# A change to a kernel

A Trainium2 kernel in Tile. Each change is traced through the code before it is run; then its result is given, and at the end why.

## The inputs

From the reference program:

~~~python
D_MODEL = 1024
BATCH = 1
SEQ = 256
DEPTH = 2
ATTN_HEADS = 16
HEAD_DIM = 64
ATTN_WIDTH = ATTN_HEADS * HEAD_DIM
IDX_HEADS = 8
IDX_DIM = 64
IDX_SCALE = (IDX_HEADS ** -0.5) * (IDX_DIM ** -0.5)
TOPK_MAX = 256
Q_BLOCK = 128
ROPE_THETA = 10000.0
D_INNER = 2 * D_MODEL
SSM_HEAD_DIM = 64
SSM_HEADS = D_INNER // SSM_HEAD_DIM
SSM_GROUPS = 4
HEADS_PER_GROUP = SSM_HEADS // SSM_GROUPS
D_STATE = 128
SSM_CONV = 4
SSM_CHUNK = 256
XBC_WIDTH = D_INNER + 2 * SSM_GROUPS * D_STATE
D_FF = 2816
FFN_CONV = 3
EPS = 1e-6
SPLITS = (ATTN_WIDTH, ATTN_WIDTH, ATTN_WIDTH, IDX_HEADS * IDX_DIM, IDX_DIM, IDX_HEADS,
          D_INNER, XBC_WIDTH, SSM_HEADS, D_MODEL, D_MODEL)
IN_WIDTH = sum(SPLITS)
SPLIT_POINTS = tuple(int(v) for v in np.cumsum(SPLITS)[:-1])
MLA_HEADS = 8
MLA_NOPE = 64
MLA_ROPE = 32
MLA_QK = MLA_NOPE + MLA_ROPE
MLA_V = 64
MLA_Q_RANK = 384
MLA_KV_RANK = 256
ROPE_BASE = 10000.0
GLA_HEADS = 4
GLA_DK = 64
GLA_DV = 128
GLA_GATE_RANK = 16
GLA_TAU = 16.0
def setup_inputs(seed=0):
    out = dict(first_inputs(seed))
    for name, value in second_inputs(seed + 1).items():
        if name != "x":
            out[name + "_2"] = value
    return out
def setup_inputs(seed=0):
    import zlib
    import numpy as np
    out = dict(_drawn_inputs(seed))
    spreads = {}
    factors = {'q_norm_g': 6.884,
     'k_norm_g': 6.712,
     'ssm_conv_b': 8.0,
     'd_skip': 3.078,
     'ffn_conv_b': 8.0,
     'norm1_g_2': 3.066,
     'mla_q_norm_g_2': 8.0,
     'mla_kv_norm_g_2': 8.0,
     'mla_q_head_g_2': 8.0,
     'mla_k_head_g_2': 8.0,
     'gla_b_gate_2': 3.114,
     'gla_out_g_2': 6.472,
     's5_lam_re_2': 64.0,
     's5_lam_im_2': 24.192,
     's5_b_re_2': 33.864,
     's5_b_im_2': 34.128,
     's5_c_re_2': 34.016,
     's5_c_im_2': 34.672,
     's5_log_dt_2': 25.488,
     's5_b_glu_2': 62.724,
     'gate_b_2': 8.0,
     'norm2_g_2': 4.225}
    for name, (base, spread) in spreads.items():
        noise = np.random.default_rng([zlib.crc32(name.encode()), seed]).standard_normal(out[name].shape)
        drawn = base * np.exp(spread * noise) if base else spread * noise
        out[name] = __import__('jax').numpy.asarray(drawn.astype(out[name].dtype))
    for name, factor in factors.items():
        out[name] = (out[name] * factor).astype(out[name].dtype)
    return out
~~~

## The kernel

This version passes the check below. Parts that the changes do not touch are left out, as marked.

~~~python
import math
from contextlib import ExitStack
import numpy as np
import concourse.bass as bass
import concourse.tile as tile
from concourse import mybir
from concourse._compat import with_exitstack
import concourse._compat as _compat
def _quiet(msg, *args, **kwargs):
    pass
_compat.warn_once_per_call_stack = _quiet
# ... lines 12 to 17 stand in the diff
AX = mybir.AxisListType
EPS = 1e-6
RSQRT_BITS = 0x5F3759DF
T = 256
# ... lines 22 to 33 left out
SP = 1024
# ... lines 35 to 41 left out
EARLY = (0, 4)
def weight_plan():
    plan = []
# ... lines 45 to 112 left out
        for hf in range(2):
# ... lines 114 to 134 left out
def place(plan):
    out, stream, pos, col, parts = [], [], None, SP, 0
    for s in plan:
        if s[0] == "ada":
            out.append(None)
            stream.append(s)
            continue
        if col + s[4] > SP:
            pos, col = len(stream), 0
            stream.append(("w", parts))
            parts += 1
# ... lines 146 to 152 stand in the diff
def small_params(inp):
    items = []
    def add(key, a):
        items.append((key, a))
# ... lines 157 to 179 left out
    at, n = {}, 0
    for key, a in items:
        at[key] = (n, a.shape[1])
        n += a.shape[1]
    return at, np.ascontiguousarray(np.concatenate([a for _, a in items], axis=1))
def constants():
    p = np.arange(128)
    items = {}
# ... lines 188 to 191 left out
    items["blk64"] = ((p[None, :] >= p[:, None]) & (p[None, :] // 64 == p[:, None] // 64)).astype(np.float32)
    e = np.arange(0, 64, 2, dtype=np.float32) / np.float32(64)
    inv = np.float32(1) / (10000.0 ** e.astype(np.float64)).astype(np.float32)
    items["inv"] = np.broadcast_to(inv, (128, 32)).astype(np.float32)
    e2 = -np.arange(0, 32, 2, dtype=np.float32) / np.float32(32)
    inv2 = (10000.0 ** e2.astype(np.float64)).astype(np.float32)
# ... lines 198 to 204 stand in the diff
        n += a.shape[1]
    return at, np.ascontiguousarray(np.concatenate(list(items.values()), axis=1).astype(np.float32))
def lay_out(inp):
    inp = {k: np.asarray(v) for k, v in inp.items()}
    arr = {}
    plan = weight_plan()
    places, stream = place(plan)
# ... lines 212 to 218 left out
    for s, at in zip(plan, places):
# ... lines 220 to 234 left out
    for l in range(2):
        lre, lim = inp["s5_lam_re_2"][l].T, inp["s5_lam_im_2"][l].T
        ldt = np.broadcast_to(inp["s5_log_dt_2"][l][None, :], (64, 32))
        bre = inp["s5_b_re_2"][l].transpose(1, 0, 2).reshape(64, 512)
        bim = inp["s5_b_im_2"][l].transpose(1, 0, 2).reshape(64, 512)
        cre = inp["s5_c_re_2"][l].transpose(2, 0, 1).reshape(64, 512)
        cim = inp["s5_c_im_2"][l].transpose(2, 0, 1).reshape(64, 512)
        top = np.concatenate([lre, lim, ldt, bre, bim, cre, cim], axis=1)
# ... lines 243 to 252 stand in the diff
        self.h, self.l, self.per = hi, lo, per
    def hi(self, k):
# ... lines 255 to 260 stand in the diff
    V, S, G, PE, SY = nc.vector, nc.scalar, nc.gpsimd, nc.tensor, nc.sync
    cpool = ctx.enter_context(tc.tile_pool(name="cpool", bufs=1))
    wpool = ctx.enter_context(tc.tile_pool(name="wpool", bufs=1))
    slots = ctx.enter_context(tc.tile_pool(name="slots", bufs=1))
    tmp = ctx.enter_context(tc.tile_pool(name="tmp", bufs=1))
# ... lines 266 to 271 stand in the diff
    PDN = 2
    LATE = 6
# ... lines 274 to 276 left out
    NTH = 2
# ... lines 278 to 289 left out
    S.dma_start(cact, bass.AP(tensor=a["c"].tensor, offset=a["c"].offset, ap=[[0, 128], [1, 1024]]))
# ... lines 291 to 299 left out
    def C(key):
        o, n = cst_at[key]
        return cst[:, o:o + n]
    def P(key, j=None):
        o, n = pp_at[key]
        return pp[:, o:o + n] if j is None else pp[:, o + j:o + j + 1]
    ident = C("ident")
    def slot(dt=F32, name="s4"):
        return slots.tile([128, 4, 256], dt, name=name, tag="s4", bufs=NSLOT)
    def fill(name):
        return slots.tile([128, 4, 256], F32, name=name, tag="fill", bufs=NFILL)
    def t256(name="t256", dt=F32):
        return tmp.tile([128, 256], dt, name=name, tag="t256", bufs=N256)
    def t512(name="t512", dt=F32):
        return tmp.tile([128, 512], dt, name=name, tag="t512", bufs=N512)
    def t384(name):
        return tmp.tile([128, 384], F32, name=name, tag="t384", bufs=N384)
    def tiny(n, name="tiny"):
        return tmp.tile([128, n], F32, name=name, tag=f"tiny{n}", bufs={24: 1, 16: 4, 64: 1}.get(n, 8))
# ... lines 319 to 322 left out
    plan = weight_plan()
    places, stream = place(plan)
    AHEAD = 3
    NRAW = 5
    NHI = 4
# ... lines 328 to 334 stand in the diff
        until[i] = wpos[k + AHEAD] if k + AHEAD < len(wpos) else len(stream) - 1
    first_use = {}
    for s, at in zip(plan, places):
        if at is not None:
            first_use.setdefault(at[0], s[0])
    def make(i):
        raw = wpool.tile([128, SP], F32, name="raw", tag="raw", bufs=NRAW)
        what = stream[i]
        with tc.high_priority(offset=PRIO):
            if what[0] == "w":
                st["load"] = SY.dma_start(raw, a["w"][what[1]]).ins
                hi = wpool.tile([128, SP], F32R, name="whi", tag="whi", bufs=NHI)
                lo = wpool.tile([128, SP], F32R, name="wlo", tag="wlo", bufs=NLO)
                S.activation(hi, raw, AF.Copy)
                name = first_use[i]
                eng = V if name in SHARE and what[1] % SHARE[name] == 0 else G
                eng.tensor_tensor(lo, raw, hi, OP.subtract)
                split[i] = (hi, lo)
            else:
                ada_part(raw, what[1], what[2])
# ... lines 355 to 360 stand in the diff
    def weight(n, name):
        while plan[st["at"]][0] == "ada":
            st["at"] += 1
        i = st["at"]
# ... lines 365 to 371 stand in the diff
        st["last"] = (pos, col, n)
        return hi[:, col:col + n], lo[:, col:col + n]
    def lin_t(name, src, kts, m=128, parts=(128,), n=T):
        ps = pmm()
# ... lines 376 to 385 left out
    def joined(at):
        pos, col, n = at[0]
# ... lines 388 to 390 left out
        hi, lo = split[pos]
# ... lines 392 to 400 left out
        ps = [pmm(), pmm()]
# ... lines 402 to 413 left out
    def to_hl(dst, k, src, bias=None, scale=None, eng=None):
# ... lines 415 to 428 left out
        for _ in range(3):
# ... lines 430 to 437 left out
    def add_squares(ps, sq, first, last, col=0):
# ... lines 439 to 441 left out
    def sumsq(tiles, ps=None, col=0):
        ps = px() if ps is None else ps
# ... lines 444 to 448 left out
    def spread(r, ps, col=0):
# ... lines 450 to 454 left out
    def xt(j):
        return X[j // 4][:, j % 4, :]
    class Norm:
        def __init__(self, gcol=None, shift=None, late=0):
            self.ps, self.gcol = px(), gcol
            self.acc = tmp.tile([128, T], F32, name="nacc", tag="nacc", bufs=1)
            self.done, self.late, self.shift = 0, late, shift
            if shift is None:
                self.xg = None if gcol is None else new_hl(8, "xg")
            elif not late:
                self.room()
        def room(self):
            room = [[slot(dt, "xg").rearrange("p a b -> p (a b)")[:, :3 * (T + 2)].rearrange(
                "p (a b) -> p a b", a=3) for dt in (F32R, F32R)] for _ in range(3)]
            self.xg = HL([x for x, _ in room], [x for _, x in room], 3)
            for i, (x, y) in enumerate(room):
                n = min(3, 8 - 3 * i)
                s_ = self.shift[:, 3 * i:3 * i + n, None].to_broadcast([128, n, 2])
                S.activation(x[:, :n, T:], s_, AF.Copy)
                V.tensor_tensor(y[:, :n, T:], s_, x[:, :n, T:], OP.subtract)
        def add(self, j):
            sq = t256("sq") if j else self.acc
            S.activation(sq, xt(j), AF.Square)
            if 0 < j < 7:
                V.tensor_tensor(self.acc, self.acc, sq, OP.add)
            if j >= 6:
                add_squares(self.ps, self.acc if j == 6 else sq, j == 6, j == 7)
            if self.late and j == self.late:
                self.room()
            if self.gcol is not None and j >= self.late:
                for k in range(self.done, j + 1):
                    g = self.gcol[:, k:k + 1]
                    hi = self.xg.hi(k)[:, :T]
                    S.activation(hi, xt(k), AF.Identity, scale=g)
                    V.scalar_tensor_tensor(self.xg.lo(k)[:, :T], xt(k), g, hi, OP.mult, OP.subtract)
                self.done = j + 1
        def close(self):
            self.v = mean_eps(self.ps[:, :2], 2, D)
            self.r = tmp.tile([128, T], F32, name="nr", tag="nr", bufs=1)
            S.activation(self.r, spread(rsqrt(self.v, 2), px()), AF.Copy)
        def tile(self, h, j, gcol, shift=None):
            v = t256("nv")
            V.scalar_tensor_tensor(v, xt(j), gcol[:, j:j + 1], self.r, OP.mult, OP.mult)
            to_hl(h, j, v, None if shift is None else shift[:, j:j + 1])
# ... lines 499 to 509 left out
        S.activation(cs, scratch, AF.Sin, bias=hpi, scale=-1.0)
    def log1pexp_neg(x, y, mk):
        e, z, z2 = mk("e"), mk("z"), mk("z2")
        S.activation(e, x, AF.Abs)
        S.activation(e, e, AF.Exp, scale=-1.0)
# ... lines 515 to 520 left out
            V.scalar_tensor_tensor(y, y, LOG1P[k], z2, OP.add, OP.mult)
# ... lines 522 to 527 stand in the diff
    cth = slot(name="cth").rearrange("p a b -> p (a b)")
    S.activation(cth, cact, AF.Tanh, scale=0.5)
# ... lines 530 to 532 left out
    def ada_part(w, l, col):
# ... lines 534 to 537 left out
        at = col % 8 * 2 + col // 8
# ... lines 539 to 549 left out
    def ada_done(l, cols):
        if cols[0] < 16:
            V.tensor_reduce(mods[l][:, cols[0]:cols[-1] + 1:cols.step], seg[l][:, cols[0]:cols[-1] + 1:cols.step],
# ... lines 553 to 565 stand in the diff
    S.dma_start(posi, a["pos"])
# ... lines 567 to 645 left out
    def scale1(l, ks):
        cs = slice(ks[0], ks[-1] + 1)
# ... lines 648 to 650 left out
    def block1(l):
        nx = norms.pop()
        with tc.high_priority(offset=0 if l else 2 * PRIO):
            nx.close()
        g1, s1 = gmod[l][:, 0:8], modb[l][:, 0:8]
        if l:
            first = [lin_t("w_in", nx.xg, range(8), n=T + 2) for _ in range(EARLY[l])]
        h = new_hl(8, "h")
        ga, gm = [fill("ga"), fill("ga")], [fill("gm"), fill("gm")]
        for k in range(8):
# ... lines 661 to 663 left out
            elif k < EARLY[l]:
                sc, u = tiny(1, "sc"), t256("upre")
                S.activation(sc, first[k][:, T:T + 1], AF.Copy, scale=0.5)
# ... lines 667 to 672 stand in the diff
        for k in range(8):
            PE.matmul(ps[:104, :T], wm[k][0], h.hi(k), start=k == 0, stop=False)
            PE.matmul(ps[:104, :T], wm[k][0], h.lo(k), start=False, stop=False)
            PE.matmul(ps[:104, :T], wm[k][1], h.hi(k), start=False, stop=k == 7)
            for p_ in pn:
# ... lines 678 to 689 left out
        for nm, hf in (("q", 1), ("k", 0), ("k", 1)):
# ... lines 691 to 727 left out
        bias = {}
        for t in (1, 0):
# ... lines 730 to 733 left out
            sc = tmp.tile([128, nk], F32, name="bias", tag=f"bias{t}", bufs=1)
# ... lines 735 to 746 left out
            for r in range(8):
                m8 = tiny(8, "m8")
                V.max(m8, sc)
                V.match_replace(sc, m8, sc, SENT)
# ... lines 751 to 756 stand in the diff
            tb = gain_tables(rows, gofs, rcos, rsin, 32, "tb" + nm)
            TT[nm] = [slot(name=nm + "T"), slot(name=nm + "T")]
            for t in range(2):
                r = rs[nm][:, t * 16:(t + 1) * 16]
                xr = slot(name=nm + "r").rearrange("p a b -> p (a b)")
# ... lines 762 to 764 left out
                V.tensor_tensor(x3, x3, r[:, :, None].to_broadcast([128, 16, 64]), OP.mult)
                for q in range(2):
                    transpose_to(TT[nm][q][:, :, t * 128:(t + 1) * 128],
# ... lines 768 to 773 stand in the diff
            for s in range(1, taps):
                V.scalar_tensor_tensor(dst[:, s:], ps[:, :T - s], w(taps - 1 - s), dst[:, s:], OP.mult, OP.add)
        def silu2(u):
            th = tmp.tile([128, 256], F32, name="th", tag="th", bufs=NTH)
            S.activation(th, u, AF.Tanh, scale=0.5)
            V.scalar_tensor_tensor(u, th, 1.0, u, OP.add, OP.mult)
        for gs in (ga, gm):
            for j in range(EARLY[l] if gs is ga else 0, 8):
                pg = lin_t("w_in", h, range(8))
                S.activation(gs[j // 4][:, j % 4, :], pg[:, :T], AF.Tanh, scale=0.5)
        cbms = []
        for g in range(4):
# ... lines 786 to 792 left out
            pc = px()
# ... lines 794 to 800 left out
        for hf in range(2):
# ... lines 802 to 804 left out
        ys = [None] * 4
        att = attention(range(0, 16, 4), qT, kT, 0.125, lambda t: bias[t],
                        lambda t, hh: vN[t][:, hh * 64:hh * 64 + 64], o)
        for n in range(16):
# ... lines 809 to 811 left out
            if j == 0:
                ys[g] = slot(name="xs")
            ps = lin_t("w_in", h, range(8))
            conv(ps[:, :T], "c", n, 4, ys[g][:, j, :])
# ... lines 816 to 821 stand in the diff
            for half in range(2):
                csb = slot(name="csb")
                with tc.issue_after(st["load"]):
                    SY.dma_start(csb, bass.AP(tensor=csd.tensor, offset=csd.offset + g * 2048 + half * 1024,
# ... lines 826 to 846 left out
        def attn_out(n):
            for _ in range(n):
                j = next(outs)
                pa = lin_t("w_attn_o", o, range(8))
# ... lines 851 to 854 left out
        for g in range(4):
            cs_now, cs_next = cs_next, load_cs(g + 1) if g < 3 else None
            xs, cbm, zs, xdt = ys[g], cbms[g], slot(name="zs"), xdt_next
            for pair in range(4):
# ... lines 859 to 882 left out
                pz = lin_t("w_in", h, range(8))
# ... lines 884 to 890 left out
            if g < 3:
# ... lines 892 to 897 stand in the diff
            gg = gm[j // 4][:, j % 4, :]
            V.scalar_tensor_tensor(gg, gg, 1.0, pa[:, :T], OP.add, OP.mult)
            V.tensor_tensor(gg, gg, ga[j // 4][:, j % 4, :], OP.add)
            to_hl(mx, j, gg, scale=0.5)
# ... lines 902 to 904 left out
        V.scalar_tensor_tensor(g2, modb[l][:, 32:40], 1.0, P(("n2", l)), OP.add, OP.mult)
        nx = Norm(g2, s2)
        for j in range(8):
# ... lines 908 to 913 stand in the diff
        h2 = new_hl(8, "h")
        us = []
        for j in range(8):
            if j < 4:
                sc, u = tiny(1, "sc"), t256("upre")
# ... lines 919 to 944 left out
        for j in range(8):
            ps = lin_t("w_down", f, range(22))
            V.scalar_tensor_tensor(xt(j), ps[:, :T], modb[l][:, 40 + j:41 + j], xt(j), OP.mult, OP.add)
            nx.add(j)
            for _ in range(PDN):
# ... lines 950 to 955 stand in the diff
        SY.dma_start(lam[:, 0:96], a["s5"][l][:, 0:96])
        b12, cc = flat(fill("s5b")), flat(slot(name="s5c"))
        SY.dma_start(b12, a["s5"][l][:, 96:1120])
        SY.dma_start(cc, a["s5"][l][:, 1120:2144])
        lre, lim, ldt = lam[:, 0:32], lam[:, 32:64], lam[:, 64:96]
# ... lines 961 to 964 left out
        k32 = lambda: small[:, next(nsm), :]
        step, re, im, th, lr = k32(), k32(), k32(), k32(), k32()
        S.activation(step, ldt, AF.Exp)
        V.tensor_scalar(lr, lre, -1e-4, None, OP.min)
# ... lines 969 to 984 stand in the diff
        V.tensor_tensor(pr, pr, mg, OP.mult)
        V.tensor_tensor(pi, pi, mg, OP.mult)
        yield
        den, c1, c2, t1, lm = k32(), k32(), k32(), k32(), k32()
        lbr, lbi = v3(pr)[:, :, 1], v3(pi)[:, :, 1]
# ... lines 990 to 1002 left out
        cA, cB, v2 = k32(), k32(), k32()
# ... lines 1004 to 1011 left out
        b3 = g16(bbar)
        V.tensor_tensor(b3, b1, bb(c1, 16), OP.mult)
        V.tensor_tensor(g16(tt), b2, bb(v2, 16), OP.mult)
        V.tensor_tensor(bbar, bbar, tt, OP.add)
        S.activation(uu[0:64], pr[0:64], AF.Copy)
        S.activation(uu[64:128], pi[64:128], AF.Copy, scale=-1.0)
# ... lines 1018 to 1080 stand in the diff
            wa, wb, wc, we = (c64(t512("w" + i)) for i in "abce")
            V.tensor_tensor(wa, w3[:, :, 0:64], bl3[:, 0], OP.mult)
            V.tensor_tensor(wb, w3[:, :, 64:128], bl3[:, 1], OP.mult)
            V.tensor_tensor(wc, w3[:, :, 0:64], bl3[:, 1], OP.mult)
# ... lines 1085 to 1162 stand in the diff
        flat = lambda x: x.rearrange("p a b -> p (a b)")
        nx = norms.pop()
        nx.close()
        ve = tiny(2, "ve")
# ... lines 1167 to 1175 left out
        misc = t256("misc2")
        V.tensor_tensor(misc[:48], ps_m[:48, :T], nx.r[:48], OP.mult)
# ... lines 1178 to 1183 stand in the diff
            sumsq([lat[nm][:, j, :] for j in range(n)], ps, 2 * i)
        for i, (nm, n, key, width) in enumerate(sums):
            V.scalar_tensor_tensor(v[:, 2 * i:2 * i + 2], ps[:, 2 * i:2 * i + 2], 1.0 / width, ve, OP.mult, OP.add)
        r4 = rsqrt(v, 4)
        for i, (nm, n, key, width) in enumerate(sums):
            c, r = lat[nm], spread(r4[:, 2 * i:2 * i + 2], px())
            lat[nm] = new_hl(n, nm)
            for j in range(n):
                v = t256("cv")
                V.scalar_tensor_tensor(v, c[:, j, :], P((key, l), j), r, OP.mult, OP.mult)
                to_hl(lat[nm], j, v)
# ... lines 1195 to 1211 stand in the diff
        vs = flat(slot(name="mv")).rearrange("p (f t h d) -> p f t h d", f=2, t=2, d=64)
        for hf in range(2):
            qn, kn = flat(slot(name="mq")), flat(slot(name="mk"))
            src.append({"q": [qn[:, t * 384:(t + 1) * 384] for t in range(2)],
# ... lines 1216 to 1225 left out
        pa = px()
# ... lines 1227 to 1231 left out
        for j in range(2):
            S.activation(la[:, j * 256:(j + 1) * 256], pa[:, j * 256:(j + 1) * 256], AF.Identity,
                         bias=P(("bg", l), j))
# ... lines 1235 to 1245 left out
        S.activation(en, bc, AF.Exp, scale=-1.0)
# ... lines 1247 to 1252 left out
        for t, p_ in enumerate(lin_n(w, h, range(8), 512)):
# ... lines 1254 to 1269 left out
        ob, oa = new_hl(4, "ob"), new_hl(4, "oa")
# ... lines 1271 to 1307 left out
        for n in range(24):
# ... lines 1309 to 1313 left out
            if j == 0:
                gates[br] = [slot(name="gate") for _ in range(2)]
            ps = lin_t(w, h, range(8))
            S.activation(gates[br][j // 4][:, j % 4, :], ps[:, :T], AF.Tanh,
# ... lines 1318 to 1323 stand in the diff
                gg = gates[br][j // 4][:, j % 4, :]
                V.scalar_tensor_tensor(gg, gg, 1.0, ps[:, :T], OP.add, OP.mult)
                if br != 1:
                    g0 = gates[1][j // 4][:, j % 4, :]
                    V.tensor_tensor(g0, g0, gg, OP.add)
# ... lines 1329 to 1332 left out
        for _ in steps:
# ... lines 1334 to 1339 left out
        oc = new_hl(4, "oc")
        bgh = tiny(4, "bgh")
        V.tensor_scalar(bgh, P(("bglu", l)), 0.5, None, OP.mult)
        for j in range(4):
            ps = lin_t("s5_w_glu_2", yhl, range(4))
            t = t256("oc")
# ... lines 1346 to 1351 stand in the diff
        for j in range(8):
# ... lines 1353 to 1358 stand in the diff
        for j in range(8):
            nx.tile(h2, j, nx.gcol)
        f = new_hl(32, "f")
        for q in range(32):
            v = t256("fv")
# ... lines 1364 to 1369 left out
        if l == 0:
            nx = Norm(P(("m1", 1)))
            norms.append(nx)
        for j in range(8):
            ps = lin_t("w_ff2_2", f, range(32))
# ... lines 1375 to 1380 stand in the diff
        for t in range(2):
# ... lines 1382 to 1406 left out
        for hh in range(4):
# ... lines 1408 to 1410 left out
            rs = slice(64 * q, 64 * q + 64)
# ... lines 1412 to 1420 left out
        for j in range(2):
            po = px()
            for q in range(2):
                hh, c0 = 2 * j + q, q * 256
                for t in range(2):
                    PE.matmul(po[:, c0 + t * 128:c0 + (t + 1) * 128], gvN[t][:, hh * 128:(hh + 1) * 128],
                              am[q][:, j * 256 + t * 128:j * 256 + (t + 1) * 128], start=True, stop=False,
                              skip_group_check=True)
                    for n in range(max(1, 2 * t), 2 * t + 2):
                        PE.matmul(po[:, c0 + n * 64:c0 + (n + 1) * 64], sp[hh][:, n - 1, :],
                                  gqf[:, j * 256 + n * 64:j * 256 + (n + 1) * 64], start=False, stop=True,
                                  skip_group_check=True)
# ... lines 1433 to 1440 left out
        for j in range(2):
            pr = px()
            for q in range(2):
                spread(r[:, 4 * j + 2 * q:4 * j + 2 * q + 2], pr, col=q * 256)
            oo = oos[j]
            V.scalar_tensor_tensor(oo, oo, P(("og", l), 0), pr, OP.mult, OP.mult)
            V.tensor_tensor(oo, oo, gr[:, 2 * j:2 * j + 2, :].rearrange("p a b -> p (a b)"), OP.mult)
# ... lines 1448 to 1457 stand in the diff
            on = ons[t][:, 2 * q:2 * q + 2, :].rearrange("p a b -> p (a b)")
            transpose_to(on.rearrange("p (a c) -> p a c", c=128),
                         [X[q][:, j, t * 128:(t + 1) * 128] for j in range(4)], 128, 128)
            (S if t else SY).dma_start(out[0, t * 128:(t + 1) * 128, q * 512:(q + 1) * 512], on)
def kernel(**inputs):
# ... lines 1463 to 1466 left out
    pp_at, _ = small_params({k: np.asarray(v) for k, v in inputs.items()})
    cst_at, _ = constants()
# ... lines 1469 to 1477 left out
~~~

## The check

Each version is built for the chip and then run in the instruction-level simulator with its race detector on. The run must end, and the outputs must be finite and agree with the reference within bounds. A version can fail by a data race, a semaphore race, a deadlock, NaN or inf, wrong values, a read of memory that it has not written, or a refusal by the build. The simulator fills memory that was never written with NaN and refuses most reads of bytes that still belong to an earlier tile. Tile gives a tile its slot at its first write; tiles of one tag take their slots in the order in which the code first writes them, while other ready work may be reordered; a deadlock over slots is found when the kernel is built.

## Change 1, to the kernel above

~~~diff
--- before.py
+++ after.py
@@ -12,6 +12,7 @@
 _compat.log.warn_once_per_call_stack = _quiet
 F32 = mybir.dt.float32
 F32R = mybir.dt.float32r
+BF16 = mybir.dt.bfloat16
 I32 = mybir.dt.int32
 AF = mybir.ActivationFunctionType
 OP = mybir.AluOpType
@@ -146,7 +147,7 @@
         out.append((pos, col))
         col += s[4]
     return out, stream
-S5_PERM = np.arange(512).reshape(4, 8, 16).transpose(0, 2, 1).reshape(-1)
+S5_PERM = np.arange(512).reshape(4, 4, 2, 16).transpose(0, 2, 3, 1).reshape(-1)
 def _cols(a):
     a = np.asarray(a).reshape(-1, 128)
     return np.ascontiguousarray(a.T)
@@ -198,7 +199,7 @@
     ang = np.arange(T, dtype=np.float32)[:, None] * inv2[None, :]
     cs = np.stack([np.cos(ang.astype(np.float64)), np.sin(ang.astype(np.float64))]).astype(np.float32)
     items["rope2"] = cs.reshape(2, 2, 128, 16).transpose(2, 0, 1, 3).reshape(128, 64)
-    items["bval"] = np.broadcast_to(np.arange(32, dtype=np.float32), (128, 32))
+    items["bval"] = np.broadcast_to(np.arange(64, dtype=np.float32), (128, 64))
     at, n = {}, 0
     for k, a in items.items():
         at[k] = (n, a.shape[1])
@@ -243,10 +244,9 @@
         bot = np.concatenate([lre, lim, ldt, bim, bre, cre, cim], axis=1)
         s5.append(np.concatenate([top, bot], axis=0))
     arr["s5"] = np.ascontiguousarray(np.stack(s5))
-    sb = [np.stack([inp[n][l].transpose(2, 0, 1).reshape(16, 4, 512) for n in ("s5_b_re_2", "s5_b_im_2")], axis=2)
-          for l in range(2)]
-    sb = np.stack(sb).transpose(0, 2, 1, 3, 4).reshape(2, 4, 1, 16, 1024)
-    arr["s5b"] = np.ascontiguousarray(np.broadcast_to(sb, (2, 4, 8, 16, 1024))).reshape(2, 4, 128, 1024)
+    sb = np.stack([inp[n].reshape(2, 2, 8, 2, 64, 16) for n in ("s5_b_re_2", "s5_b_im_2")])
+    sb = sb.transpose(1, 2, 4, 6, 0, 3, 5).reshape(2, 2, 2, 1, 16, 1024)
+    arr["s5b"] = np.ascontiguousarray(np.broadcast_to(sb, (2, 2, 2, 4, 16, 1024))).reshape(2, 2, 128, 1024)
     return arr
 class HL:
     def __init__(self, hi, lo, per=4):
@@ -255,6 +255,8 @@
         return self.h[k // self.per][:, k % self.per, :]
     def lo(self, k):
         return self.l[k // self.per][:, k % self.per, :]
+TAP = None
+STAGES = None
 @with_exitstack
 def program(ctx: ExitStack, tc: tile.TileContext, a, out, pp_at, cst_at):
     nc = tc.nc
@@ -266,6 +268,9 @@
     ps_mm = ctx.enter_context(tc.tile_pool(name="psmm", bufs=1, space=bass.MemoryType.PSUM))
     ps_x = ctx.enter_context(tc.tile_pool(name="psx", bufs=1, space=bass.MemoryType.PSUM))
     dram = ctx.enter_context(tc.tile_pool(name="dram", bufs=1, space=bass.MemoryType.DRAM))
+    def tap(name, ap):
+        if TAP is not None:
+            TAP(nc, name, ap)
     NSLOT = 21
     NFILL = 4
     PUP = 4
@@ -328,7 +333,7 @@
     NLO = 3
     PRIO = 1500
     split = {}
-    st = {"at": 0, "made": 0}
+    st = {"at": 0, "made": 0, "first": 0, "end": len(stream)}
     until = {}
     wpos = [i for i, x in enumerate(stream) if x[0] == "w"]
     for k, i in enumerate(wpos):
@@ -355,6 +360,8 @@
     def need_ada(l, cols):
         for i, x in enumerate(stream):
             if x[0] == "ada" and x[1] == l and x[2] in cols:
+                if i < st["first"]:
+                    make(i)
                 while st["made"] <= i:
                     make(st["made"])
                     st["made"] += 1
@@ -365,7 +372,7 @@
         assert plan[i][0] == name and plan[i][4] == n, (plan[i], name, n)
         pos, col = places[i]
         st["at"] += 1
-        while st["made"] <= min(until[pos], len(stream) - 1):
+        while st["made"] <= min(until[pos], st["end"] - 1):
             make(st["made"])
             st["made"] += 1
         hi, lo = split[pos]
@@ -522,6 +529,7 @@
         V.scalar_tensor_tensor(y, y, LOG1P[0], z, OP.add, OP.mult)
     def transpose_to(dst, srcs, m, ncol):
         ps = px()
+        w = 512 // len(srcs) if len(srcs) > 4 else 128
         for j, s in enumerate(srcs):
             PE.transpose(ps[:m, j * ncol:(j + 1) * ncol], s, ident[:ncol, :ncol])
         S.activation(dst, ps[:m, :len(srcs) * ncol].rearrange("p (j c) -> p j c", c=ncol), AF.Copy)
@@ -553,13 +561,14 @@
                             AX.X, OP.add)
         pick = lambda x: x[:, cols[0]:cols[-1] + 1:cols.step]
         V.tensor_tensor(pick(modb[l]), pick(mods[l]), pick(P(("b_ada", l))), OP.add)
+    stages = STAGES or ["b10", "b11", "b20", "b21"]
     with tc.high_priority(offset=2 * PRIO):
         for t in range(2):
             xf = xns[t]
             for q in range(2):
                 transpose_to(X[q][:, :, t * 128:(t + 1) * 128],
                              [xf[:, (q * 4 + j) * 128:(q * 4 + j + 1) * 128] for j in range(4)], 128, 128)
-        norms = [Norm()]
+        norms = [Norm(P(("m1", int(stages[0][2]))) if stages[0][1] == "2" else None)]
         for j in range(8):
             norms[0].add(j)
     posi = cpool.tile([128, 2], I32, name="posi")
@@ -667,6 +676,7 @@
                 V.tensor_tensor(u, first[k][:, :T], nx.r, OP.mult)
                 S.activation(ga[k // 4][:, k % 4, :], u, AF.Tanh, bias=sc, scale=0.5)
             nx.tile(h, k, g1, s1)
+        tap(f"h1_{l}", [h.hi(k) for k in range(8)])
         rows = load_rows(l * 320, 128)
         wm = [joined([(weight(n, "w_in"), st["last"])[1] for n in (32, 64, 8)]) for _ in range(8)]
         ps, pn = px(), [[pmm(), pmm()] for _ in range(2)]
@@ -751,6 +761,7 @@
             V.tensor_scalar(sc, sc, SPLIT_AT, NEG, OP.is_gt, OP.mult)
             V.tensor_tensor(sc, sc, cz, OP.min)
             bias[t] = sc
+            tap(f"bias{t}_{l}", [bias[t]])
         TT = {}
         rs = {nm: rsqrt(mean_eps(ss[nm], 32, 64), 32) for nm in "qk"}
         for nm, gofs in (("q", 0), ("k", 64)):
@@ -768,6 +779,7 @@
                                  [xr[:, (q * 4 + j) * 128:(q * 4 + j + 1) * 128] for j in range(4)], 128, 128)
         qT = lambda hh: TT["q"][hh // 8][64 * (hh % 2):64 * (hh % 2) + 64, (hh // 2) % 4, :]
         kT = lambda hh: TT["k"][hh // 8][64 * (hh % 2):64 * (hh % 2) + 64, (hh // 2) % 4, :]
+        tap(f"qT_{l}", [TT["q"][j // 4][:, j % 4, :] for j in range(8)])
         def conv(ps, kind, j, taps, dst):
             w = lambda i: P((kind + "w", l, i), j)
             S.activation(dst, ps, AF.Identity, bias=P((kind + "b", l), j), scale=w(taps - 1))
@@ -816,6 +828,7 @@
             silu2(ys[g][:, j, :])
         for _ in att:
             pass
+        tap(f"oat_{l}", [o.hi(k) for k in range(8)])
         y = HL([], [])
         def load_cs(g):
             out = []
@@ -892,6 +905,7 @@
                 xdt_next = ssm_head(g + 1)
         ssm_norm(3)
         attn_out(sum(ATTN_O[4]))
+        tap(f"y_{l}", [ys[k // 4][:, k % 4, :] for k in range(16)])
         mx = new_hl(8, "mx")
         for j in range(8):
             pa = lin_t("w_ssm_o", y, range(16))
@@ -908,6 +922,7 @@
             ps = lin_t("w_out", mx, range(8))
             V.scalar_tensor_tensor(xt(j), ps[:, :T], modb[l][:, 16 + j:17 + j], xt(j), OP.mult, OP.add)
             nx.add(j)
+        tap(f"xm_{l}", [xt(k) for k in range(8)])
         f = new_hl(22, "f")
         nx.close()
         first = [lin_t("w_up", nx.xg, range(8), n=T + 2) for _ in range(4)]
@@ -950,6 +965,7 @@
                 next(prep, None)
         for _ in prep:
             pass
+        tap(f"xf_{l}", [xt(k) for k in range(8)])
     def s5_prep(l):
         flat = lambda x: x.rearrange("p a b -> p (a b)")
         lam = flat(slot(name="s5lam"))
@@ -969,16 +985,14 @@
         V.tensor_tensor(re, lr, step, OP.mult)
         V.tensor_tensor(im, lim, step, OP.mult)
         reduce_angle(th, im, lambda n: tiny(32, n))
-        pa, pb, pc = flat(fill("s5pa")), flat(fill("s5pb")), flat(slot(name="s5pc"))
-        part = lambda x, i: x[:, i * 288:(i + 1) * 288]
-        pr, pi, mg = part(pa, 0), part(pa, 1), part(pa, 2)
-        an, nn, ab = part(pb, 0), part(pb, 1), part(pb, 2)
-        uu, vv = part(pc, 0), part(pc, 1)
-        v3 = lambda x: x.rearrange("p (g d) -> p g d", d=9)
+        pw = flat(fill("s5pw"))
+        pr, pi, mg, an, nn, ab = (pw[:, i * 160:(i + 1) * 160] for i in range(6))
+        uu, vv = lam[:, 640:800], lam[:, 800:960]
+        v3 = lambda x: x.rearrange("p (g d) -> p g d", d=5)
         bb = lambda x, n: x[:, :, None].to_broadcast([128, x.shape[1], n])
-        dval = C("bval")[:, 0:9][:, None, :].to_broadcast([128, 32, 9])
-        V.tensor_tensor(v3(an), dval, bb(th, 9), OP.mult)
-        V.tensor_tensor(v3(mg), dval, bb(re, 9), OP.mult)
+        dval = C("bval")[:, 0:5][:, None, :].to_broadcast([128, 32, 5])
+        V.tensor_tensor(v3(an), dval, bb(th, 5), OP.mult)
+        V.tensor_tensor(v3(mg), dval, bb(re, 5), OP.mult)
         S.activation(mg, mg, AF.Exp)
         reduce_angle(an, an, lambda n: nn)
         sincos(pi, pr, an, ab)
@@ -1018,63 +1032,62 @@
         S.activation(vv[0:64], pi[0:64], AF.Copy)
         S.activation(vv[64:128], pr[64:128], AF.Copy)
         yield
-        gc, gt = t256("gc"), t256("gt")
-        g8 = lambda x: x.rearrange("p (k d g) -> p k g d", d=8, k=2)
-        v4 = lambda x: v3(x)[:, :, 1:9].rearrange("p (k g) d -> p k g d", k=2)
-        b4 = lambda x: x.rearrange("p (k g) -> p k g", k=2)[:, :, :, None].to_broadcast([128, 2, 16, 8])
-        V.tensor_tensor(g8(gc), v4(pr), b4(cA), OP.mult)
-        V.tensor_tensor(g8(gt), v4(pi), b4(cB), OP.mult)
+        gc, gt = t256("gc")[:, :128], t256("gt")[:, :128]
+        g4 = lambda x: x.rearrange("p (d g) -> p g d", d=4)
+        v4 = lambda x: v3(x)[:, :, 1:5]
+        b4 = lambda x: x[:, :, None].to_broadcast([128, 32, 4])
+        V.tensor_tensor(g4(gc), v4(pr), b4(cA), OP.mult)
+        V.tensor_tensor(g4(gt), v4(pi), b4(cB), OP.mult)
         V.tensor_tensor(gc, gc, gt, OP.add)
-        gd = dram.tile([2, 128, 128], F32, name=f"gd{l}")
-        gs_ = t256("gs")
+        gd = dram.tile([128, 128], F32, name=f"gd{l}")
+        gs_ = t256("gs")[:, :128]
         pg = px()
-        for k in range(2):
-            PE.transpose(pg[:, k * 128:(k + 1) * 128], gc[:, k * 128:(k + 1) * 128], ident)
-        S.activation(gs_, pg[:, :256], AF.Copy)
-        for k in range(2):
-            SY.dma_start(gd[k], gs_[:, k * 128:(k + 1) * 128])
-        ph, r8 = k32(), k32()
-        V.tensor_scalar(ph, th, 8.0, None, OP.mult)
+        PE.transpose(pg[:, :128], gc, ident)
+        S.activation(gs_, pg[:, :128], AF.Copy)
+        SY.dma_start(gd, gs_)
+        ph, r4 = k32(), k32()
+        V.tensor_scalar(ph, th, 4.0, None, OP.mult)
         reduce_angle(ph, ph, lambda n: tiny(32, n))
-        S.activation(r8, re, AF.Exp, scale=8.0)
+        S.activation(r4, re, AF.Exp, scale=4.0)
         yield
-        kd = dram.tile([16, 32, 240], F32, name=f"kd{l}")
-        wd = dram.tile([4, 128, 1024], F32, name=f"wd{l}")
-        dpd = dram.tile([4, 128, 1024], F32, name=f"dpd{l}")
-        phd = dram.tile([4, 128, 768], F32, name=f"phd{l}")
-        s5_ready[l] = (kd, wd, dpd, phd)
-        zt = fill("s5z")[:16].rearrange("p a b -> p (a b)")[:, :896].rearrange("p (g c) -> p g c", g=8)
+        kd = dram.tile([16, 32, 112], F32, name=f"kd{l}")
+        wd = dram.tile([2, 128, 1024], F32, name=f"wd{l}")
+        dpd = dram.tile([2, 128, 1024], F32, name=f"dpd{l}")
+        phd = dram.tile([4, 128, 1024], F32, name=f"phd{l}")
+        rd = dram.tile([128, 32], F32, name=f"rd{l}")
+        s5_ready[l] = (kd, wd, dpd, phd, rd)
+        SY.dma_start(rd, r4)
+        zt = t512("s5z")[:16, :384].rearrange("p (g c) -> p g c", g=8)
         G.memset(zt, 0.0)
         for q in range(4):
-            SY.dma_start(kd[:, q * 8:(q + 1) * 8, 0:112], zt)
-        b32 = lambda x: x.rearrange("p (g b) -> p g b", b=32)
-        for q in range(4):
-            gs = slice(q * 8, (q + 1) * 8)
-            g8d = lambda x: flat(x).rearrange("p (g d c) -> p g d c", g=8, d=8)
+            SY.dma_start(kd[:, q * 8:(q + 1) * 8, 0:48], zt)
+        for k in range(2):
+            gs = slice(k * 16, (k + 1) * 16)
+            g8d = lambda x: flat(x).rearrange("p (g d c) -> p g d c", g=16, d=4)
             dp, dt_ = g8d(fill("dp")), g8d(fill("dpt"))
-            cb = lambda x: x[:, gs][:, :, None, :].to_broadcast([128, 8, 8, 16])
-            ub = lambda x: v3(x)[:, gs, 0:8][:, :, :, None].to_broadcast([128, 8, 8, 16])
+            cb = lambda x: x[:, gs][:, :, None, :].to_broadcast([128, 16, 4, 16])
+            ub = lambda x: v3(x)[:, gs, 0:4][:, :, :, None].to_broadcast([128, 16, 4, 16])
             V.tensor_tensor(dp, cb(cre), ub(uu), OP.mult)
             V.tensor_tensor(dt_, cb(cim), ub(vv), OP.mult)
             V.tensor_tensor(dp, dp, dt_, OP.subtract)
-            SY.dma_start(dpd[q], dp.rearrange("p g d c -> p (g d c)"))
+            SY.dma_start(dpd[k], dp.rearrange("p g d c -> p (g d c)"))
             for hf in range(2):
                 pk = px()
-                for i in range(4):
-                    g = q * 8 + hf * 4 + i
-                    PE.matmul(pk[:16, i * 128:(i + 1) * 128], b3[:, g, :], dp[:, hf * 4 + i, :, :],
+                g0 = k * 16 + hf * 8
+                for i in range(8):
+                    PE.matmul(pk[:16, i * 64:(i + 1) * 64], b3[:, g0 + i, :], dp[:, hf * 8 + i, :, :],
                               start=True, stop=True)
                 ks = t512("ks")[:16]
                 S.activation(ks, pk[:16], AF.Copy)
-                SY.dma_start(kd[:, q * 8 + hf * 4:q * 8 + hf * 4 + 4, 112:240], ks.rearrange("p (g c) -> p g c", g=4))
+                SY.dma_start(kd[:, g0:g0 + 8, 48:112], ks.rearrange("p (g c) -> p g c", g=8))
             yield
             gl, bl = flat(fill("gl")), flat(fill("bl"))
-            for j in range(8):
-                SY.dma_start(gl[j * 16:(j + 1) * 16],
-                             bass.AP(tensor=gd.tensor,
-                                     offset=gd.offset + (q // 2) * 16384 + ((7 - j) * 16 + (q % 2) * 8) * 128,
-                                     ap=[[0, 16], [1, 1024]]))
-            SY.dma_start(bl, a["s5b"][l, q])
+            for e in range(2):
+                for j in range(4):
+                    SY.dma_start(gl[e * 64 + j * 16:e * 64 + (j + 1) * 16].rearrange("p (g c) -> p g c", c=128),
+                                 bass.AP(tensor=gd.tensor, offset=gd.offset + ((3 - j) * 32 + k * 16 + e) * 128,
+                                         ap=[[0, 16], [256, 8], [1, 128]]))
+            SY.dma_start(bl, a["s5b"][l, k])
             w3 = gl.rearrange("p (g c) -> p g c", c=128)
             bl3 = bl.rearrange("p (r g c) -> p r g c", r=2, g=8)
             c64 = lambda x: x.rearrange("p (g c) -> p g c", c=64)
@@ -1085,78 +1098,97 @@
             V.tensor_tensor(we, w3[:, :, 64:128], bl3[:, 0], OP.mult)
             V.tensor_tensor(w3[:, :, 0:64], wa, wb, OP.subtract)
             V.tensor_tensor(w3[:, :, 64:128], wc, we, OP.add)
-            SY.dma_start(wd[q], gl)
+            SY.dma_start(wd[k], gl)
             yield
-            phs_ = fill("phases")
-            phc, phs, dec, pha = (phs_[:, i, :] for i in range(4))
-            V.tensor_tensor(b32(pha), C("bval")[:, None, :].to_broadcast([128, 8, 32]), bb(ph[:, gs], 32), OP.mult)
-            pn = t256("phn")
+        for q in range(4):
+            phs_ = flat(fill("phases"))
+            phc, phs = phs_[:, :512], phs_[:, 512:]
+            pha, pn = t512("pha"), t512("phn")
+            V.tensor_tensor(pha.rearrange("p (g b) -> p g b", b=64),
+                            C("bval")[:, None, :].to_broadcast([128, 8, 64]), bb(ph[:, q * 8:(q + 1) * 8], 64), OP.mult)
             reduce_angle(pha, pha, lambda n: pn)
             sincos(phs, phc, pha, pn)
-            S.activation(b32(dec), bb(r8[:, gs], 32), AF.Copy)
-            G.memset(b32(dec)[:, :, 0:1], 0.0)
-            SY.dma_start(phd[q], flat(phs_)[:, :768])
+            SY.dma_start(phd[q], phs_)
             yield
     s5_ready = {}
     def s5_run(l, uT, ud):
         flat = lambda x: x.rearrange("p a b -> p (a b)")
-        b32 = lambda x: x.rearrange("p (g b) -> p g b", b=32)
-        kd, wd, dpd, phd = s5_ready[l]
-        yd = dram.tile([4, 128, 256], F32, name=f"yd{l}")
-        g128 = lambda x: x.rearrange("p (g c) -> p g c", c=128)
+        b64 = lambda x: x.rearrange("p (g b) -> p g b", b=64)
+        kd, wd, dpd, phd, rd = s5_ready[l]
+        yd = dram.tile([4, 2, 64, 256], F32, name=f"yd{l}")
+        r4 = tiny(32, "s5r")
+        SY.dma_start(r4, rd)
+        toep = flat(slot(name="toep")).rearrange("p (g c) -> p g c", c=64)
+        def load_toep():
+            with tc.issue_after(st["load"]):
+                for e in range(2):
+                    for j in range(4):
+                        SY.dma_start(toep[e * 64 + j * 16:e * 64 + (j + 1) * 16],
+                                     kd.rearrange("c (g e) x -> c e g x", e=2)[:, e, :, (3 - j) * 16:(3 - j) * 16 + 64])
         def load(q):
-            toep, w3, dp = (flat(fill(n)) for n in ("toep", "wst", "dpl"))
-            phs_ = fill("phasel")
+            if q % 2 == 0:
+                w3, dp = (flat(fill(n)) for n in ("wst", "dpl"))
+                held[:] = [w3.rearrange("p (g c) -> p g c", c=128), dp.rearrange("p (g c) -> p g c", c=64)]
+            phs_ = flat(fill("phasel"))
             with tc.issue_after(st["load"]):
-                SY.dma_start(w3, wd[q])
-                SY.dma_start(flat(phs_)[:, :768], phd[q])
-                for j in range(8):
-                    SY.dma_start(g128(toep)[j * 16:(j + 1) * 16],
-                                 kd[:, q * 8:(q + 1) * 8, (7 - j) * 16:(7 - j) * 16 + 128])
-                SY.dma_start(dp, dpd[q])
-            return g128(toep), g128(w3), g128(dp), phs_
+                if q % 2 == 0:
+                    SY.dma_start(w3, wd[q // 2])
+                SY.dma_start(phs_, phd[q])
+                if q % 2 == 0:
+                    SY.dma_start(dp, dpd[q // 2])
+            return held[0], held[1], phs_
+        held = []
         ahead = load(0)
+        load_toep()
         urs = []
         for q in range(4):
-            urs.append(t256("ur"))
-            SY.dma_start(urs[q], ud[q].rearrange("j p b -> (j p b)").rearrange("(p c) -> p c", p=128))
+            urs.append(b64(t256("ur")))
+            SY.dma_start(urs[q], ud[q].rearrange("e j p b -> (e j p b)").rearrange("(p g b) -> p g b", p=128, b=64))
         yield
         for q in range(4):
-            toep, w3, dp, phs_ = ahead
-            phc, phs, dec = (phs_[:, i, :] for i in range(3))
+            w3, dp, phs_ = ahead
+            phc, phs = phs_[:, :512], phs_[:, 512:]
             ur = urs[q]
             pz = px()
             for i in range(8):
-                PE.matmul(pz[:, i * 32:(i + 1) * 32], w3[:, i, :], b32(ur)[:, i, :], start=True, stop=True)
-            zr, zs = t256("zr"), t256("zs")
-            S.activation(zs[0:64], pz[64:128, :256], AF.Copy)
-            S.activation(zs[64:128], pz[0:64, :256], AF.Copy, scale=-1.0)
-            V.tensor_tensor(zr, pz[:, :256], phc, OP.mult)
+                e, g = i % 2, i // 2
+                PE.matmul(pz[:, i * 64:(i + 1) * 64], w3[64 * e:64 * e + 64, q % 2 * 4 + g, :],
+                          ur[64 * e:64 * e + 64, g, :], start=True, stop=True)
+            zr, zs = t512("zr"), t512("zs")
+            S.activation(zs[0:64], pz[64:128], AF.Copy)
+            S.activation(zs[64:128], pz[0:64], AF.Copy, scale=-1.0)
+            V.tensor_tensor(zr, pz, phc, OP.mult)
             V.tensor_tensor(zs, zs, phs, OP.mult)
             V.tensor_tensor(zr, zr, zs, OP.add)
-            vb, vs = t256("vb"), t256("vs")
-            V.tensor_tensor_scan(vb, dec, zr, 0.0, OP.mult, OP.add)
+            vb, vs = t512("vb"), t512("vs")
+            G.memset(b64(vb)[:, :, 0:1], 0.0)
+            for i in range(8):
+                V.tensor_tensor_scan(b64(vb)[:, i, 1:64], r4[:, q * 8 + i:q * 8 + i + 1].to_broadcast([128, 63]),
+                                     b64(zr)[:, i, 0:63], 0.0, OP.mult, OP.add)
             S.activation(vs[0:64], vb[64:128], AF.Copy, scale=-1.0)
             S.activation(vs[64:128], vb[0:64], AF.Copy)
-            V.tensor_tensor(vb, vb, phc, OP.mult)
-            V.tensor_tensor(vs, vs, phs, OP.mult)
+            for x, p_ in ((vb, phc), (vs, phs)):
+                V.tensor_tensor(b64(x)[:, :, 1:64], b64(x)[:, :, 1:64], b64(p_)[:, :, 0:63], OP.mult)
             V.tensor_tensor(vb, vb, vs, OP.add)
+            dpq = dp[:, q % 2 * 8:q % 2 * 8 + 8, :]
             ahead = load(q + 1) if q < 3 else None
             yield
             py = px()
             for i in range(8):
-                PE.matmul(py[:, i * 32:(i + 1) * 32], toep[:, i, :], b32(ur)[:, i, :], start=True, stop=False,
+                e, g = i % 2, i // 2
+                rs, cs = slice(64 * e, 64 * e + 64), slice(g * 64, (g + 1) * 64)
+                PE.matmul(py[rs, cs], toep[rs, q * 4 + g, :], ur[rs, g, :], start=True, stop=False,
                           skip_group_check=True)
-                PE.matmul(py[:, i * 32 + 1:(i + 1) * 32], dp[:, i, :], b32(vb)[:, i, 0:31],
-                          start=False, stop=True, skip_group_check=True)
+                PE.matmul(py[rs, cs], dpq[:, i, :], b64(vb)[:, i, :], start=False, stop=True, skip_group_check=True)
             yj = t256("yj")
             S.activation(yj, py[:, :256], AF.Copy)
-            S.dma_start(yd[q], yj)
-            yt = t256("yt")
-            SY.dma_start(yt.rearrange("p (j b) -> p j b", j=8),
-                        yd[q].rearrange("p c -> (p c)").rearrange("(j p b) -> p j b", j=8, b=32))
-            uq = uT[:, q, :].rearrange("p (b j) -> p j b", j=8)
-            V.scalar_tensor_tensor(uq, uq, P(("s5d", l), q), yt.rearrange("p (j b) -> p j b", j=8), OP.mult, OP.add)
+            S.dma_start(yd[q].rearrange("e p c -> (e p) c"), yj)
+            yt = t256("yt").rearrange("p (j b) -> p j b", j=4)
+            for e in range(2):
+                SY.dma_start(yt[64 * e:64 * e + 64],
+                             yd[q, e].rearrange("p c -> (p c)").rearrange("(j p b) -> p j b", j=4, b=64))
+            uq = uT[:, q, :].rearrange("p (b j) -> p j b", j=4)
+            V.scalar_tensor_tensor(uq, uq, P(("s5d", l), q), yt, OP.mult, OP.add)
             yield
     def block2(l):
         w = "w_in_2"
@@ -1178,6 +1210,7 @@
         h = new_hl(8, "h")
         for j in range(8):
             nx.tile(h, j, nx.gcol)
+        tap(f"h2_{l}", [h.hi(k) for k in range(8)])
         ps, v = px(), tiny(4, "cv")
         sums = (("cq", 3, "qng", 384), ("ckv", 2, "kvng", 256))
         for i, (nm, n, key, width) in enumerate(sums):
@@ -1195,17 +1228,22 @@
         kpe = tmp.tile([128, 2, 48], F32, name="kpe", tag="kpe", bufs=1)
         transpose_to(kpe, [misc[:48, t * 128:(t + 1) * 128] for t in range(2)], 128, 48)
         uT, uj = slot(name="uT"), slot(name="uj")
-        ud = dram.tile([4, 8, 128, 32], F32, name=f"ud{l}")
+        ud = dram.tile([4, 2, 4, 64, 64], F32, name=f"ud{l}")
         for q in range(4):
             ps = lin_t(w, h, range(8))
             S.activation(uT[:, q, :], ps[:, :T], AF.Copy)
-            V.tensor_copy(uj[:, q, :].rearrange("p (j b) -> p j b", j=8), ps[:, :T].rearrange("p (b j) -> p j b", j=8))
-            S.dma_start(ud[q].rearrange("j p b -> p j b"), uj[:, q, :].rearrange("p (j b) -> p j b", j=8))
+            ujq = uj[:, q, :].rearrange("p (j b) -> p j b", j=4)
+            V.tensor_copy(ujq, ps[:, :T].rearrange("p (b j) -> p j b", j=4))
+            for e in range(2):
+                S.dma_start(ud[q, e].rearrange("j p b -> p j b"), ujq[64 * e:64 * e + 64])
         gr = slot(name="gr")
         for j in range(4):
             ps = lin_t(w, h, range(8))
             S.activation(gr[:, j, :], ps[:, :T], AF.Tanh, scale=0.5)
             V.scalar_tensor_tensor(gr[:, j, :], gr[:, j, :], 1.0, ps[:, :T], OP.add, OP.mult)
+        if l not in s5_ready:
+            for _ in s5_prep(l):
+                pass
         steps = s5_run(l, uT, ud)
         rows = load_rows(l * 320 + 128, 192)
         src = []
@@ -1318,6 +1356,8 @@
                          bias=gbh[:, br * 8 + j:br * 8 + j + 1], scale=0.5)
         for _ in chain:
             pass
+        tap(f"ob_{l}", [ob.hi(k) for k in range(4)])
+        tap(f"oa_{l}", [oa.hi(k) for k in range(4)])
         def branch(br, nm, src_):
             for j in range(8):
                 ps = lin_t(nm, src_, range(4))
@@ -1346,6 +1386,7 @@
             S.activation(t, ps[:, :T], AF.Tanh, bias=bgh[:, j:j + 1], scale=0.5)
             V.scalar_tensor_tensor(t, t, 1.0, y5[:, j, :], OP.add, OP.mult)
             to_hl(oc, j, t, scale=0.5)
+        tap(f"oc_{l}", [oc.hi(k) for k in range(4)])
         mg = new_hl(8, "mg")
         branch(2, "w_br_s5_2", oc)
         nx = Norm(P(("m2", l)))
@@ -1353,6 +1394,7 @@
             ps = lin_t("w_out_2", mg, range(8))
             V.tensor_tensor(xt(j), ps[:, :T], xt(j), OP.add)
             nx.add(j)
+        tap(f"xm2_{l}", [xt(k) for k in range(8)])
         nx.close()
         first = [lin_t("w_ff1_2", nx.xg, range(8)) for _ in range(4)]
         h2 = new_hl(8, "h")
@@ -1375,6 +1417,7 @@
             V.tensor_tensor(xt(j), ps[:, :T], xt(j), OP.add)
             if l == 0:
                 nx.add(j)
+        tap(f"xf2_{l}", [xt(k) for k in range(8)])
     def gla(l, ef, gqf, gkf, ke, gvN, gr, ob):
         f512 = t512
         kN = f512("kN").rearrange("p (t c) -> p t c", t=2)
@@ -1448,10 +1491,17 @@
             for q in range(2):
                 to_hl(ob, 2 * j + q, oo[:, q * 256:(q + 1) * 256], scale=0.5)
             yield
-    for l in range(2):
-        block1(l)
-    for l in range(2):
-        block2(l)
+    start = {"b10": ("w_in", 0), "b11": ("w_in", 1), "b20": ("w_in_2", 0), "b21": ("w_in_2", 1)}
+    order = ["b10", "b11", "b20", "b21"]
+    at = [next(i for i, x in enumerate(plan) if x[:2] == start[k]) for k in order]
+    first, last = order.index(stages[0]), order.index(stages[-1])
+    if first:
+        st["at"] = at[first]
+        st["made"] = st["first"] = places[at[first]][0]
+    if last < 3:
+        st["end"] = max(x[0] for x in places[:at[last + 1]] if x is not None) + 1
+    for s in stages:
+        (block1 if s[1] == "1" else block2)(int(s[2]))
     ons = [slot(name="on") for _ in range(2)]
     for q in range(2):
         for t in range(2):
~~~

### Trace

1. Hunks in order.
 - `BF16`, `TAP`, `STAGES`, `tap(...)`: names and debug calls.
 - `S5_PERM`: channel order q, e, c, g. `bval`: 32 to 64 columns. `s5b`: `(2,2,128,1024)`.
 - `st["first"]`, `st["end"]`, `need_ada`, `weight`: bounds of the weight stream.
 - `transpose_to`: `w`. `stages`: first `Norm`, driver at the end.
 - `s5_prep`: block length 8 to 4; one fill `pw` for `pa`/`pb`; `uu`, `vv` move into `lam`; `gd`, `kd`, `wd`, `dpd`, `phd`, new `rd`.
 - `s5_run`: `toep` in tag `s4`, `r4` in `tiny32`, `zr/zs/vb/vs` in `t512`, matmuls on partition halves, eight scans.
 - `block2`: `ud` is `[4,2,4,64,64]`, with a fallback prep.

2. Does the driver change the normal run? `stages` has all four entries, so `first=0`, `last=3`. `st["made"]` stays 0 and `end=len(stream)`, making `end - 1` the old bound. `i < st["first"]` is never true. `stages[0][1]` is "1", giving `Norm(None)` as before. The plan lookup needs name and layer as its first two fields, and those tuples are left out. `TAP` is None. `w` is unused.

3. Do the power tables fit? Six parts of 160 columns end at 960 of 1024, and 32 groups × 5 = 160. `uu`/`vv` occupy `lam[:, 640:960]`. `small` is defined in left-out lines; the printed `k32` calls number 15, or 480 columns. Placed after column 96 they would end at 576, below 640. Any further calls are unseen. `v3(...)[:, :, 1:5]` and `0:4` are inside 5.

4. Is `gd` read with the right index? `g4` puts (d, g) at d*32+g, so the transpose places it on that row. The read starts at row (3-j)*32 + k*16 + e and steps two rows, eight times. For k=1, e=1, j=0 the last row is 96+17+14=127, in bounds. `s5b` has axes l, k, e, c, r, g, n, hence group k*16+2g+e, the same group as `gl`. This agrees.

5. Is `kd` fully written? Columns 0:48 come from `zt` (16×8×48=384), and 48:112 from `ks` (8×64=512). `toep` reads from (3-j)*16 for 64 columns: j=0 reads 48:112 and j=3 reads 0:64. Lag i-j lands at column 48+(i-j)*16, and negative lags meet zeros. Sixteen groups × 64 fill the 1024-column slot. All bytes are covered.

6. Does the input layout match? Channel partition is 64e+c*4+g. The flat `ud` index is e*16384+j*4096+(c*4+g)*64+b. Splitting by 256 gives partition e*64+j*16+c and column g*64+b, as `ur` expects. Output `yj` row 64e+d*16+o reads back at d*4096+(o*4+g)*64+b, the inverse. For q=3, i=7: `w3` index 4+3 of `wd[1]` means group 16+14+1=31, `toep` index 15 with e=1 is 31, and `dpq` index 7 of 8:16 is 31. All three agree.

7. Is column 0 of `vb` written? `G.memset(b64(vb)[:, :, 0:1], 0.0)` covers it, and each scan writes 1:64 from `zr` 0:63. `vs` copies all of `vb`. Phase multiplication uses phases 0:63 on states 1:64, leaving zero at column 0. `rd` is written from `r4` before `s5_run` loads it. There is no NaN source here.

8. Can the fill rotation stall? Loads write w3, phs, dp, then phs for q=1: four slots. `load(2)` needs three more while old `dp` is still needed by q=1's `py`. By then old w3 and both earlier phase tiles have had their last readers issued, so three slots can be freed without old `dp`. The fill tag closes on the printed lines. The extra `s4` holder `toep` and the four `t512` tiles depend on `NSLOT` use and `N512` in left-out lines; a stall there is possible but not shown.

9. What array tiles does `pz` use? The call is `PE.matmul(pz[:, i * 64:(i + 1) * 64], w3[64 * e:64 * e + 64, ...], ur[64 * e:64 * e + 64, g, :], start=True, stop=True)`.
 - i=0: rows 0-63, output partitions 0-127, columns 0:64.
 - i=1: rows 64-127, output partitions 0-127, columns 64:128.
 - i=7: rows 64-127, columns 448:512.
All lie in one 2 KiB bank and in all four quadrants, and the row tile alternates with every matmul.

10. Is anything ordering i=0 and i=1? Both are TensorE instructions with no dependency between them, on disjoint columns. The Trainium skill's "PSUM — Partial Sum Buffer" says different row tiles cannot access one bank at once, that software must synchronize them, and that two such writes of one tiling mode into one bank × quadrant raise a collision at four or more fp32 columns. Here there are 64. Tile's tracking gives two TensorE instructions queue order only, which does not cover row tiles. Does in-order completion save it? The Trainium skill's "TensorE: Matmul & The Clock Gate" has matmuls of different row groups starting about 4 ns apart, so they overlap while writing. It does not close. The old code used all 128 rows (`w3[:, i, :]`), so this is new.

11. Is `py` the same? Toeplitz e=0 uses rows 0-63 into partitions 0-63; e=1 uses rows 64-127 into 64-127. These are different quadrants, and a full-row `dpq` matmul stands between them. `start=True` at i=2 clears bits in quadrants 0-1 after i=0's group has ended. The sums are right.

12. Other operands: `S.activation(zs[0:64], pz[64:128])` reads PSUM on ScalarE. `zr` takes one PSUM input on VectorE. The GpSimd memset is in SBUF. The scan's broadcast decay is a step-0 SBUF read. These look legal.

13. Weighing: layout, coverage and arithmetic hold. The alternating row tiles into the single `pz` bank occur on all four trips in both layers, with nothing ordering them. Slot pressure from `toep` and `t512` is only a possibility. The forecast is a PSUM bank conflict at `pz`, with doubt over whether the check reports that overlap.

Verdict before the run: it fails with a data race (chance of passing: 40 in 100).

### Result

The version failed with a data race.

~~~text
PsumBankConflict: PSUM bank conflict (core 0): PE WRITE(px_17286) and the earlier PE WRITE(px_17286) both use PSUM bank 7, partitions 0-31, and nothing orders them: the earlier instruction is PE instruction #9483 and engine PE is only synchronized with PE instructions through #9422. PSUM collision: two Tensor Engine matmuls from different row tiles (stationary operands at SBUF partitions 0 and 64, tiling mode 64x128) write the same PSUM bank quadrant (partitions 0-127 and 0-127) without ordering. The PE array runs different row tiles of one tiling mode concurrently; on trn2 this is NRT error 1004 (PSUM_COLLISION) at 4 or more fp32 columns per matmul and silently wrong sums at 1-2 columns.
Prior Instruction I-17287 :  PE Matmult wait:S[Activation_49]>=1439 out=[dt.float32@px_17286_set:[[512, 128], [1, 64]]] in=[dt.float32@ur_16854_set:[[256, 64], [1, 64]], dt.float32@wst_16840_set:[[1024, 64], [1, 128]]] start_tensor_calc=True stop_tensor_calc=True tile_size=(64, 128) tile_position=(0, 0) 
Current Instruction I-17288 :  PE Matmult out=[dt.float32@px_17286_set+64:[[512, 128], [1, 64]]] in=[dt.float32@ur_16854_set+16384:[[256, 64], [1, 64]], dt.float32@wst_16840_set+65536:[[1024, 64], [1, 128]]] start_tensor_calc=True stop_tensor_calc=True tile_size=(64, 128) tile_position=(64, 0) 
~~~

## Trying a fix

Steps 9 and 10 found this: I-17287 and I-17288 are `pz` matmuls i=0 and i=1, stationary partitions 0 and 64, both in `px_17286`, bank 7. Each row tile needs its own bank; `py` already separates its row tiles by quadrant.

~~~diff
--- before.py
+++ after.py
@@ -1150,13 +1150,15 @@
             phc, phs = phs_[:, :512], phs_[:, 512:]
             ur = urs[q]
-            pz = px()
+            pz = [px(), pmm()]
+            by_e = lambda x: x.rearrange("p (g e b) -> p e g b", e=2, b=64)
             for i in range(8):
                 e, g = i % 2, i // 2
-                PE.matmul(pz[:, i * 64:(i + 1) * 64], w3[64 * e:64 * e + 64, q % 2 * 4 + g, :],
+                PE.matmul(pz[e][:, g * 64:(g + 1) * 64], w3[64 * e:64 * e + 64, q % 2 * 4 + g, :],
                           ur[64 * e:64 * e + 64, g, :], start=True, stop=True)
             zr, zs = t512("zr"), t512("zs")
-            S.activation(zs[0:64], pz[64:128], AF.Copy)
-            S.activation(zs[64:128], pz[0:64], AF.Copy, scale=-1.0)
-            V.tensor_tensor(zr, pz, phc, OP.mult)
+            for e in range(2):
+                S.activation(by_e(zs)[0:64, e], b64(pz[e][64:128, :256]), AF.Copy)
+                S.activation(by_e(zs)[64:128, e], b64(pz[e][0:64, :256]), AF.Copy, scale=-1.0)
+                V.tensor_tensor(by_e(zr)[:, e], b64(pz[e][:, :256]), by_e(phc)[:, e], OP.mult)
             V.tensor_tensor(zs, zs, phs, OP.mult)
             V.tensor_tensor(zr, zr, zs, OP.add)
~~~

Each `pz` bank now receives one row tile, and `by_e` returns group 2g+e to its old columns. The `px` count stays one; one `pmm` tile is added, read before the next yield. `pn` keeps four `pmm` tiles live elsewhere, so a slot stall is unlikely, though the pool's size is unprinted. The strided halves fill all 512 columns. A later fault in the scans or `py`, hidden by the early stop, is the larger doubt. Chance of passing: 77 in 100.

The patched version passed the check.

The run confirms that one PSUM tile per row tile closes the conflict, and that the half-row `py`, left as it was, and the scans pass the check; the patched version was not run on a chip. The patch cures the fault without adding an order between the two row tiles, and keeps the half-row matmuls. The sentence "Each row tile needs its own bank" is stricter than the rule: one bank would also do if the writes of the two row tiles were ordered. It gives up the single `pz` tile: one `pmm` tile more, two reads for each old one. The forecast guessed at the `pmm` pool's size, which is not printed; the build found no deadlock.

## Why change 1 failed

Different row tiles of one tiling mode must not write one PSUM bank quadrant unordered, even in disjoint columns. The rule is in the Trainium skill's "PSUM — Partial Sum Buffer", which makes software responsible for the order. Before the change `w3[:, i, :]` contracted over all 128 rows, so there was a single row tile. A chip would be harmed: at 64 fp32 columns the page gives error 1004.

The trace in hindsight. Steps 9 and 10 decided it, and they hold. The message settles the doubt in step 13 over whether the check reports the overlap. Step 2 on plan tuples, step 3 on further `k32` calls and step 8 on `NSLOT` use and `N512` rested on left-out lines. Step 5's `16×8×48=384` is false: 8×48 gives 384 columns on each of 16 partitions, and the coverage it argues for holds. The failing version reached the simulator, so it had been built, and a deadlock over slots is found at the build: that settles step 8's slot doubt, and there was no deadlock over slots. The patched version also builds with `toep` in the `s4` tag and the same four `t512` tiles. It keeps the half-row `py` matmuls and passes, so step 11's clearance of them stands in the check.

To carry over. When a change splits a matmul's contraction into row tiles, such as the partition halves 0-63 and 64-127, check whether different row tiles write the same PSUM bank and quadrant with nothing ordering them. Disjoint columns and TensorE queue order do not make that safe.
